# A change to a kernel

A Trainium2 kernel in raw Bass. Each change is traced through the code before it is run; then its result is given, and at the end why.

## The inputs

From the reference program:

~~~python
D_MODEL = 2048
BATCH = 1
SEQ = 512
DEPTH = 1
DEC_BATCH = 8
DEC_SEQ = 4
PAST_LEN = 2048
PAGE_SIZE = 128
MIX_WIDTH = D_MODEL
NSA_HEAD_DIM = 64
NSA_HEADS = (3 * MIX_WIDTH // 4) // NSA_HEAD_DIM
NSA_KV_HEADS = 4
NSA_GROUP = NSA_HEADS // NSA_KV_HEADS
CMP_STRIDE = 16
CMP_LEN = 2 * CMP_STRIDE
SEL_LEN = 64
SEL_TOP_N = 16
NSA_WINDOW = 512
DIL_HEAD_DIM = 128
DIL_CONFIGS = ((128, 1), (512, 4), (2048, 16))
DIL_GROUPS = len(DIL_CONFIGS)
DIL_HEADS = (MIX_WIDTH // 4) // DIL_HEAD_DIM
N_ATT_HEADS = NSA_HEADS + DIL_GROUPS * DIL_HEADS
NUM_BUCKETS = 32
MAX_DISTANCE = 128
N_EXPERT_GROUPS = 4
EXPERTS_PER_GROUP = 4
N_EXPERTS = N_EXPERT_GROUPS * EXPERTS_PER_GROUP
TOP_K_EXPERT = 2
D_EXPERT = D_MODEL // 8
Q_BLOCK = 128
ALPHA = (2 * DEPTH) ** 0.25
BETA = (8 * DEPTH) ** -0.25
IN_Q_NSA = NSA_HEADS * NSA_HEAD_DIM
IN_KV_NSA = 6 * NSA_KV_HEADS * NSA_HEAD_DIM
IN_GATE = NSA_HEADS * 3
IN_DIL = DIL_GROUPS * DIL_HEADS * DIL_HEAD_DIM
NEG = -1e30
TINY = 1e-30
~~~

The reference program's inputs, by name, type and shape:

~~~text
x_prompt: float32 [1, 512, 2048]
x_sample: float32 [8, 4, 2048]
cache_nsa: float32 [1, 160, 128, 4, 4, 64]
cache_nsa_win: float32 [1, 8, 512, 2, 4, 64]
cache_dil0: float32 [1, 8, 128, 2, 4, 128]
cache_dil1: float32 [1, 8, 512, 2, 4, 128]
cache_dil2: float32 [1, 8, 2048, 2, 4, 128]
page_table: int32 [8, 16]
c_prompt: float32 [1, 2048]
c_sample: float32 [8, 2048]
rel_bias: float32 [32, 36]
w_ada: float32 [1, 2048, 12288]
b_ada: float32 [1, 12288]
w_in: float32 [1, 2048, 7752]
cmp_pool: float32 [1, 2, 32, 4]
w_o: float32 [1, 2048, 2048]
ln_g: float32 [1, 2, 2048]
ln_b: float32 [1, 2, 2048]
w_router_group: float32 [1, 2048, 4]
b_router_group: float32 [1, 4]
w_router_expert: float32 [1, 2048, 16]
b_router_expert: float32 [1, 16]
w_gate_up: float32 [1, 16, 2048, 512]
w_down: float32 [1, 16, 256, 2048]
~~~

## The kernel

This version passes the check below. Parts that the changes do not touch are left out, as marked.

~~~python
import math
from contextlib import ExitStack
import numpy as np
import concourse.bass as bass
from concourse import mybir
F32 = mybir.dt.float32
U32 = mybir.dt.uint32
I32 = mybir.dt.int32
ALU = mybir.AluOpType
ACT = mybir.ActivationFunctionType
AX = mybir.AxisListType
P = 128
D = 2048
KT = D // P
SEQ = 512
DB, DS = 8, 4
NS = DB * DS
TOK = SEQ + NS
TT = [(t * P, min(P, TOK - t * P)) for t in range((TOK + P - 1) // P)]
NTT = len(TT)
PAST = 2048
PAGE = 128
N_PAGES = PAST // PAGE
HD, NH, KV, G = 64, 24, 4, 6
DHD, DH, NG = 128, 4, 3
# ... lines 26 to 32 left out
C_DV = C_DK + NG * DH * DHD
COLS = C_DV + NG * DH * DHD
BLK = 512
NBLK = (COLS + BLK - 1) // BLK
LASTW = COLS - (NBLK - 1) * BLK
NE, DE = 16, 256
# ... lines 39 to 45 stand in the diff
NEG = -1e30
TINY = 1e-30
FORCED = 1e4
EPS = 1e-5
R_NSA = 1023
# ... lines 51 to 66 left out
def shape_tables():
# ... lines 68 to 117 left out
    tabs["real"] = (row < TOK).astype(np.float32)
    pair = np.stack([row, TOK + row], 1) + 1.0
    tabs["pair_no"] = np.where(row[:, None, :] < TOK, pair, 0.0).reshape(P, 2 * NTT).astype(np.float32)
    steps = np.concatenate([i(P), i(NE), HOME + GR * i(14)])
    tabs["steps"] = np.broadcast_to(steps, (P, P + NE + 14)).astype(np.float32).copy()
    tabs["first"] = np.broadcast_to(np.arange(16, 0, -1), (P, 16)).astype(np.float32).copy()
    return tabs
class Prog:
    def __init__(self, nc, ins, outs):
        self.nc, self.i, self.o = nc, ins, outs
        self.ctx = ExitStack()
        self.phase = None
        self.ring = self.sb("ring", [P, 4, 8, BLK])
        self.xt = self.sb("xt", [P, KT, TOK])
        self.ident = self.sb("ident_sb", [P, P])
        self.dilT = self.sb("dilT", [P, DH, NS])
# ... lines 134 to 139 stand in the diff
        self.tab_out = self.sem("tab_out")
        self.last_in = self.sem("last_in")
        self.pairs_in = [self.sem(f"pairs_in{t}") for t in range(4)]
        self.router_in = self.sem("router_in")
        self.mods_out = self.sem("mods_out")
        self.banks = [self.ctx.enter_context(nc.psum_tensor(f"bank{i}", [P, 512], F32)) for i in range(8)]
        self.proj = nc.dram_tensor("proj", [TOK, COLS], F32).ap()
        self.modd = nc.dram_tensor("modd", [9, 4 * D], F32).ap()
        self.mods = nc.dram_tensor("mods", [NS, 4 * D], F32).ap()
        self.od = nc.dram_tensor("od", [NG, SEQ, DH, 130], F32).ap()
        self.x1d = nc.dram_tensor("x1d", [TOK, D], F32).ap()
        self.hd = nc.dram_tensor("hd", [TOK, D], F32).ap()
        self.pairs = nc.dram_tensor("pairs", [2 * TOK, D], F32).ap()
# ... lines 153 to 155 left out
    def sb(self, name, shape, dt=F32, ctx=None):
        return (ctx or self.ctx).enter_context(self.nc.sbuf_tensor(name, shape, dt))
    def sem(self, name, ctx=None):
        sem = self.nc.alloc_semaphore(name)
        if ctx is not None:
            if self.phase is not ctx:
                self.phase, own = ctx, []
                self.own = own
                ctx.callback(self.nc.all_engine_barrier)
                ctx.callback(lambda: self.nc.clear_and_free_semaphores(own))
            self.own.append(sem)
        return sem
    def load_half(self, eng, slot, w, row0, col0, width=BLK, wait=None):
        if wait is not None:
            eng.wait_ge(self.ring_used, wait)
        src = w[row0:row0 + 8 * P, bass.ds(col0, width)].rearrange("(t p) c -> p t c", p=P)
        eng.dma_start(self.ring[:, slot, :, 0:width], src).then_inc(self.ring_full[slot], 16)
def load_ada(R, eng, w_ada, b, kp, slot, wait):
    if wait is not None:
        eng.wait_ge(R.ring_used, wait)
    src = w_ada[2 * kp * P:2 * (kp + 1) * P, bass.ds(b * D, D)].rearrange("(t p) c -> p t c", p=P)
    eng.dma_start(R.ring[:, slot, :, :].rearrange("p (t k) c -> p t (k c)", t=2), src).then_inc(R.ring_full[slot], 16)
def ada_product(pe, R, ct, bank, kp, slot):
    for t in range(2):
        for j in range(4):
            last = pe.matmul(bank[32 * j:32 * j + 32, :], ct[:, 2 * kp + t, :], R.ring[:, slot, 4 * t + j, :],
                             start=(kp == 0 and t == 0), stop=(kp == 7 and t == 1))
    last.then_inc(R.ring_used, 1)
def phase_ada(R, M, w_ada, w_in, rown, rowd, tblq, work):
    nc, I = R.nc, R.i
    NB = ADA_FIRST
    CB = 2 * KT // 4
    mod, ct = M["mod"], M["ct"]
    with ExitStack() as ctx:
# ... lines 190 to 207 left out
        mod_done = R.sem("mod_done", ctx)
# ... lines 209 to 211 left out
        block = ctx.enter_context(nc.Block())
        ps_mod, ps_x, ps_b = R.banks[0:2], R.banks[2:4], R.banks[4:6]
        NC = (B_COLS + 511) // 512
        bw = [min(512, B_COLS - 512 * c) for c in range(NC)]
        @block.sync
# ... lines 217 to 226 stand in the diff
                eng.dma_start(ohs[:, c % 2, :, 0:bw[c]], I["oh_smp"].rearrange("p (q c) -> p q c", q=DS)[:, :, 512 * c:512 * c + bw[c]]).then_inc(oh_in[c % 2], 16)
            spread_bias_rows(R, rown, rowd, eng)
            eng.dma_start(cs[0:1, :], I["c_prompt"]).then_inc(c_in, 16)
            eng.dma_start(cs[1:9, :], I["c_sample"]).then_inc(c_in, 16)
            eng.dma_start(R.ident[:, :], I["ident"]).then_inc(id_in, 16)
            for t, (t0, n) in enumerate(TT):
                if t >= 2:
                    eng.wait_ge(xT_ps, 4 * (t - 1))
                src = I["x_prompt"][0, t0:t0 + n, :] if t < 4 else I["x_sample"].rearrange("b q d -> (b q) d")
# ... lines 236 to 245 left out
            for j in range(4):
                src = I["b_ada"].rearrange("a (b j c) -> a j b c", b=6, j=4)[:, j]
                eng.dma_start(mod[32 * j:32 * j + 9, :, :], src.to_broadcast([9, 6, BLK])).then_inc(b_in, 16)
            eng.wait_ge(R.tab_out, 32)
        @block.scalar
        def _(act):
            act.wait_ge(c_in, 32)
            act.activation(cs[:, :], cs[:, :], ACT.Silu).then_inc(silu_done, 1)
            for t, (t0, n) in enumerate(TT):
                for j in range(4):
                    u = 4 * t + j
                    act.wait_ge(xT_ps, u + 1)
                    act.activation(R.xt[:, 4 * j:4 * j + 4, t0:t0 + n],
                                   ps_x[u % 2][:, 0:4 * n].rearrange("p (k n) -> p k n", n=n), ACT.Copy).then_inc(xT_done, 1)
        @block.tensor
        def _(pe):
# ... lines 262 to 267 left out
            def x_transposes(t, j):
                t0, n = TT[t]
# ... lines 270 to 284 left out
            for n in range(8 * NB):
                if 3 <= n < 3 + 2 * NC and n % 2:
                    sample_bias((n - 3) // 2)
                pe.wait_ge(R.ring_full[n % 4], 16 * (n // 4) + 16)
# ... lines 289 to 293 left out
            pe.wait_ge(mod_done, NB)
# ... lines 295 to 299 left out
        def _(dve):
            def modulation(b):
                dve.wait_ge(R.ring_used, 8 * b + 8)
                dve.tensor_tensor(mod[:, b, :], ps_mod[b][:, :], mod[:, b, :], ALU.add).then_inc(mod_done, 1)
            dve.memset(ct[:, :, :], 0.0).then_inc(ct_zero, 1)
            dve.memset(mod[:, :, :], 0.0).then_inc(ct_zero, 1)
            dve.wait_ge(ct_ps, 1)
            dve.wait_ge(ct_zero, 2)
            dve.tensor_copy(ct[:, :, 0:9], ps_mod[0][:, 0:9 * KT].rearrange("p (k n) -> p k n", n=9)).then_inc(ct_ready, 1)
# ... lines 309 to 314 left out
            for b in range(1, NB):
                modulation(b)
# ... lines 317 to 319 left out
            def cols_of(b):
                return modt[:, b * KT:(b + 1) * KT, :].rearrange("p (j c) r -> p j c r", j=4)
# ... lines 322 to 325 left out
            for k in range(KT):
                dve.tensor_scalar(R.xt[:, k, 0:SEQ], R.xt[:, k, 0:SEQ], modt[:, KT + k, 0:1], modt[:, k, 0:1],
                                  ALU.mult, ALU.add)
            for w in range(2):
                dve.tensor_copy(sc_s[:, w, :, :].rearrange("p k (b q) -> p k b q", q=DS),
                                modt[:, w * KT:(w + 1) * KT, 1:9].unsqueeze(3).to_broadcast([P, KT, DB, DS])).then_inc(sc_done, 1)
            xs = R.xt[:, :, SEQ:TOK]
            dve.wait_ge(sc_done, 2)
# ... lines 334 to 451 stand in the diff
def phase_bias_rows(R, rown, rowd, tblq, w_ada, work):
    nc, I = R.nc, R.i
    with ExitStack() as ctx:
        rowid = R.sb("rowid_sb", [P, 1], ctx=ctx)
# ... lines 456 to 532 left out
def phase_nsa_prompt(R, W, w_o):
    nc, I = R.nc, R.i
# ... lines 535 to 539 left out
    with ExitStack() as ctx:
        ring = R.ring[:, :, :, :].rearrange("p a b c -> p (a b c)")
# ... lines 542 to 583 left out
        def _(eng):
# ... lines 585 to 590 left out
            eng.dma_start(gn.rearrange("p (t c) -> p t c", t=4), R.proj[0:SEQ, C_GATE:C_GATE + 72].rearrange("(t p) c -> p t c", p=P)).then_inc(s["gate_in"], 16)
            for p in range(NPAIR):
                if p >= 2:
                    eng.wait_ge(s["psB" if p > 2 else "c_ps"], 6 * (p - 3) + 1 if p > 2 else 1)
                eng.dma_start(qn[p % 2], R.proj[0:SEQ, p * P:(p + 1) * P].rearrange("(t p) c -> p t c", p=P)).then_inc(s[f"q_in{p % 2}"], 16)
# ... lines 596 to 606 left out
        def _(pe):
# ... lines 608 to 637 left out
            def scores(n):
# ... lines 639 to 647 left out
                for k in ((0, 1) if kind is None else (kind,)):
                    c0 = 0 if kind is not None else P * (i + 1) * k
# ... lines 650 to 703 left out
            def values(p, x):
                kv = p // 3
                if x == 0:
                    pe.wait_ge(s["eA"], evA(6 * p + 6))
                    pe.wait_ge(s["eB"], evB(6 * p + 6))
                    if p >= 2:
                        pe.wait_ge(s["o_done"], p - 1)
                    for h in range(2):
                        at = slice(32 * h, 32 * h + 31)
                        pe.matmul(ps_o[p % 2][64 * h:64 * h + 64, :], vc[at, kv, :], ecT[p % 2][at, :], start=True, stop=False, skip_group_check=True)
                    return
                for k, kt in (((0, 2), (1, 2)), ((0, 1), (0, 3)), ((1, 1), (1, 3)), ((0, 0),), ((1, 0),))[x - 1]:
                    for h in range(2):
                        last = pe.matmul(ps_o[p % 2][64 * h:64 * h + 64, kt * P:SEQ], vn[:, k, kt, kv * HD:kv * HD + HD],
                                         eT[p % 2][:, h, k, 4 * kt:10 + kt:3, :], start=False, stop=(x == 5), skip_group_check=True)
                if x == 5:
                    last.then_inc(s["pv"], 1)
# ... lines 721 to 734 left out
        def _(dve):
# ... lines 736 to 752 left out
            def add_bias(n):
                p, t = n // 6, n % 6
                i, kind = ROW[t]
                w, c0 = P * (i + 1), 384 - P * i
# ... lines 757 to 895 left out
def copy_old_rows(R, eng, b):
    I, O = R.i, R.o
    eng.dma_start(flat_rows(O[5], b, 0, 508, 16), flat_rows(I["cache_nsa_win"], b, 4, 512, 16)).then_inc(R.copied, 16)
    for g, (win, a) in enumerate(((128, 16), (512, 32), (2048, 128))):
        eng.dma_start(flat_rows(O[7 + 2 * g], b, 0, win - 4, a), flat_rows(I[f"cache_dil{g}"], b, 4, win, a)).then_inc(R.copied, 16)
def copy_late(R, eng, part):
    I, O = R.i, R.o
    last = DB - 1
# ... lines 904 to 915 left out
        for kv, c0 in enumerate((C_DK, C_DV)):
# ... lines 917 to 941 left out
    nc, I = R.nc, R.i
# ... lines 943 to 1102 left out
def merge_weights(dve, m, lse, w, tot, ready, wait_act, chain):
# ... lines 1104 to 1112 left out
    for g in range(NG):
        ins = dve.tensor_tensor(w[:, g], lse[:, g], tot, ALU.subtract)
# ... lines 1115 to 1119 left out
    for g in range(NG):
        ins = dve.tensor_tensor(w[:, g], w[:, g], tot, ALU.mult)
    link(ins)
    return step[0]
def phase_dil_merge(R):
    nc = R.nc
    with ExitStack() as ctx:
# ... lines 1127 to 1155 left out
        def _(dve):
            n = merge_weights(dve, oc[:, :, :, 128], lse[:, :, :], w[:, :, :], tot[:, :], s["dve"],
                              lambda k: dve.wait_ge(s["act"], k), s["chain"])
            for g in range(NG):
                ins = dve.tensor_tensor(oc[:, g, :, 0:DHD], oc[:, g, :, 0:DHD], w[:, g, :].unsqueeze(2).to_broadcast([P, 16, DHD]), ALU.mult)
# ... lines 1161 to 1168 left out
S_SEL, S_SNEW, S_WIN, S_WNEW, S_CMP = 0, PAST, PAST + NS, PAST + NS + 512, PAST + 2 * NS + 512
# ... lines 1170 to 1173 left out
    eng.indirect_dma_start(out=pages[:, g, :], out_offset=None, in_=R.i["cache_nsa"].rearrange("l n t a h d -> (l n t) (a h d)"),
                           in_offset=bass.IndirectOffsetOnAxis(ap=at, axis=0)).then_inc(done[g // 4], 16)
def gather_even_pages(R, eng, pages, g0, g1):
    for g in range(g0, g1):
        gather_page(R, eng, pages, g, R.idx_all[:, g:g + 1], R.even_pages)
def phase_nsa_sample(R, even_pages):
    nc, I = R.nc, R.i
    with ExitStack() as ctx:
        ring = R.ring[:, :, :, :].rearrange("p a b c -> p (a b c)")
        xt = R.xt[:, :, :].rearrange("p a b -> p (a b)")
# ... lines 1184 to 1218 left out
        CK = ("sel0", "cmp", "sel1", "sel2", "sel3", "win")
        CR = 64
        done = lambda n: n + 1 + CR
        b0, kt_b, s_b, sm, pt_b = B[0], B[1:3], B[3:5], B[5], B[6:8]
        width = lambda k: P - 1 if CK[k] == "cmp" else 512
        PT = [("cmp", S_CMP, P - 1), ("win", S_WIN, 512), ("winn", S_WNEW, NS)] + \
             [(f"sel{c}", 512 * c, 512) for c in range(4)] + [("seln", S_SNEW, NS)]
        with nc.Block() as block:
# ... lines 1227 to 1244 left out
            def _(eng):
                for pr in range(2):
                    for par in range(2):
                        c0 = (2 * pr + par) * G * HD
# ... lines 1249 to 1265 left out
            def _(pe):
# ... lines 1267 to 1320 left out
                def transpose_p(it, bb, x):
                    r = 8 * (2 * it + bb) + x
                    name, c0, n = PT[x]
# ... lines 1324 to 1333 left out
                def values(it, bb, x, first, end):
                    r = 8 * (2 * it + bb) + x
                    name, c0, n = PT[x]
                    if name not in ("winn", "seln"):
                        pe.wait_ge(s["pt_ready"], done(r + 1 if name in ("win", "sel3") else r))
                    for t in range((n + P - 1) // P):
                        w = min(P, n - t * P)
                        for kv in range(KV):
                            if name == "cmp":
                                v = kcn[0:P - 1, 256 + 64 * kv:320 + 64 * kv]
                            elif name == "win":
                                v = win[bb][:, t, 256 + 64 * kv:320 + 64 * kv]
                            elif name == "winn" or name == "seln":
                                v = skv[:, 5 if name == "winn" else 3, 64 * kv:64 * kv + 64]
                            else:
                                v = pages[bb][:, 4 * int(name[3]) + t, 768 + 64 * kv:832 + 64 * kv]
                            last = pe.matmul(sm[32 * kv:32 * kv + 32, 256:320], pts[x % 2][0:w, t * P + 32 * kv:t * P + 32 * kv + 32], v,
                                             start=(first and t == 0), stop=(end and (t + 1) * P >= n))
                    return last
# ... lines 1353 to 1590 left out
def phase_dil_sample(R):
    nc, I = R.nc, R.i
# ... lines 1593 to 1596 left out
    with ExitStack() as ctx:
        xt = R.xt[:, :, :].rearrange("p a b -> p (a b)")
# ... lines 1599 to 1616 left out
        st = {n: R.sb("d_" + n, [P, NG], ctx=ctx) for n in ("m", "nm", "den", "lse", "w", "rd")}
# ... lines 1618 to 1748 left out
        def _(dve):
# ... lines 1750 to 1803 left out
            for g in range(NG):
                ins = dve.tensor_scalar(e[:, g, :], e[:, g, :], st["w"][:, g:g + 1], None, ALU.mult)
# ... lines 1806 to 1816 left out
def wo_quarters(pe, R, slot, nb, half):
    for k in range(8):
        for j in range(4):
            last = pe.matmul(R.banks[7][32 * j:32 * j + 32, nb * P:(nb + 1) * P], R.xt[:, 8 * half + k, SEQ:TOK],
                             R.ring[:, slot, k, P * j:P * j + P], start=(half == 0 and k == 0), stop=(half == 1 and k == 7),
                             skip_group_check=True)
# ... lines 1823 to 1825 left out
def phase_wo_norm(R, W, w_o, first, next_loads):
    nc, I = R.nc, R.i
    NB = D // BLK
    HALF = D // 2
    xs_rows = I["x_sample"].rearrange("b q d -> (b q) d")
    with ExitStack() as ctx:
# ... lines 1832 to 1886 left out
        def _(pe):
            def product(u, t, nb, free):
                sl = 2 * (nb % 2)
                if u >= 5:
                    pe.wait_ge(s["evac"], u - 4)
                for k in range(KT):
                    mm = pe.matmul(u_bank[u % 5][:, :], R.xt[:, k, t * P:(t + 1) * P], R.ring[:, sl + k // 8, k % 8, :],
                                   start=(k == 0), stop=(k == KT - 1))
                    if free and k % 8 == 7:
                        mm.then_inc(R.ring_used, 1)
                return mm
# ... lines 1898 to 1907 left out
            def logits(t, ready, count):
                t0, n = TT[t]
# ... lines 1910 to 1912 left out
                for k in range(KT):
                    last = pe.matmul(R.banks[7][0:n, 20 * t:20 * t + 20], R.xt[:, k, t0:t0 + n], W["wr"][:, k, :], start=(k == 0), stop=(k == KT - 1),
                                     skip_group_check=True)
                return last
            for u in range(2 * NB):
# ... lines 1918 to 1922 left out
                if t == 1:
                    for half in range(2):
                        mm = wo_quarters(pe, R, 2 * (nb % 2) + half, nb, half)
                        mm.then_inc(R.ring_used, 1)
            for u in range(2 * NB, 4 * NB):
# ... lines 1928 to 1933 left out
                mm = product(u, t, nb, t == 3)
# ... lines 1935 to 1959 left out
        def _(dve):
            dve.memset(eps[:, :], EPS).then_inc(s["eps"], 1)
            def evac(u, t, nb):
# ... lines 1963 to 2118 left out
def pair_views(R):
    ring = R.ring[:, :, :, :].rearrange("p a b c -> p (a b c)")
# ... lines 2121 to 2139 left out
        for n, src in (("lng", "ln_g"), ("lnb", "ln_b")):
            eng.dma_start(four("f" + n)[q], R.i[src][0, 1:2, :].rearrange("t (n j c) -> j t n c", j=4, c=P)[j].to_broadcast([NS, D // BLK, P])).then_inc(R.last_in, 16)
def phase_last_norm(R, W, outs):
    nc, I = R.nc, R.i
    NB = D // BLK
# ... lines 2145 to 2278 left out
def phase_router(R, W):
    nc, I = R.nc, R.i
    BIG = 1e30
    NP = 2 * NTT
    with ExitStack() as ctx:
        lg = R.sb("lg", [P, NTT, 20], ctx=ctx)
        br, first, before, real, pair_no, steps = (W[n] for n in ("br", "first", "before", "real", "pair_no", "steps"))
# ... lines 2286 to 2294 left out
        extra, home = (R.sb(f"rt_e{i}", [P, 16], ctx=ctx) for i in range(2))
# ... lines 2296 to 2301 left out
        prod = R.sb("rt_prod", [P, 2, NTT, 16], ctx=ctx)
# ... lines 2303 to 2469 left out
def phase_experts(R, W, w_gu, w_dn, first):
# ... lines 2471 to 2474 left out
    with ExitStack() as ctx:
# ... lines 2476 to 2486 left out
        def slot(n, c):
# ... lines 2488 to 2500 left out
        def _(eng):
            eng.wait_ge(R.mods_out, 16)
            for j in range(NE):
                for half in range(2 if j >= 2 else 0):
                    eng.wait_ge(R.ring_used, gu_done(j - 2) - 1 + half)
                    sl = 2 * (j % 2) + half
                    eng.dma_start(R.ring[:, sl, :, :], w_gu[j].rearrange("(p t) c -> p t c", p=P)[:, 8 * half:8 * half + 8, :]).then_inc(R.ring_full[sl], 16)
# ... lines 2508 to 2510 left out
            eng.wait_ge(R.ring_used, gu_done(NE - 1))
# ... lines 2512 to 2514 left out
            for t, f in enumerate(pair_views(R)):
                for i in range(2):
                    eng.dma_start(f[i], R.pairs[i * TOK + t * P:i * TOK + (t + 1) * P, :]).then_inc(R.pairs_in[t], 16)
        @block.gpsimd
        def _(eng):
            def gather(j):
                if j >= 2:
                    eng.wait_ge(s["hsT_ps"], 4 * (j - 2) + 4)
                eng.indirect_dma_start(out=hs[j % 2][:, :], out_offset=None, in_=R.hd,
                                       in_offset=bass.IndirectOffsetOnAxis(ap=own[:, 0, j:j + 1], axis=0),
                                       bounds_check=TOK - 1, oob_is_err=False).then_inc(s[f"hs_in{j % 2}"], 16)
            def scatter(j):
                eng.wait_ge(s["y_done"], 4 * j + 4)
                eng.indirect_dma_start(out=R.pairs, out_offset=bass.IndirectOffsetOnAxis(ap=own[:, 1, j:j + 1], axis=0),
                                       in_=y[j % 2][:, :], in_offset=None,
                                       bounds_check=2 * TOK - 1, oob_is_err=False).then_inc(s[f"y_out{j % 2}"], 16)
# ... lines 2531 to 2538 left out
            def near(j):
                for q in range(2):
                    if j:
                        eng.wait_ge(R.ring_used, gu_done(j - 1) - 1 + q)
# ... lines 2543 to 2546 left out
            def far(n):
                x, r = n // 3, n % 3
                if n < 2:
                    eng.wait_ge(R.ring_used, gu_done(NE - 1))
# ... lines 2551 to 2587 left out
        def _(pe):
# ... lines 2589 to 2600 left out
            def gate_up(j, half):
# ... lines 2602 to 2605 left out
                if j < NE:
                    pe.wait_ge(R.ring_full[2 * (j % 2) + half], 16 * (first + j // 2) + 16)
# ... lines 2608 to 2611 left out
                    last.then_inc(R.ring_used, 1)
# ... lines 2613 to 2662 left out
        def _(act):
            for j in range(NGT):
# ... lines 2665 to 2671 left out
                act.activation(hidT[j % 2][:, :, :].rearrange("p f r -> p (f r)"), x_bank[:, 0:2 * P], ACT.Copy).then_inc(s["hidT_done"], 1)
                if j >= 2:
                    act.wait_ge(s[f"y_out{j % 2}"], 16 * (j // 2))
                for c in range(4):
                    act.wait_ge(s["dn"], 4 * j + c + 1)
                    act.activation(y[j % 2][:, c * BLK:(c + 1) * BLK], d_bank[c][:, :], ACT.Copy).then_inc(s["y_done"], 1)
        @block.vector
        def _(dve):
            def evac(j, g):
# ... lines 2681 to 2684 left out
            for g in range(4):
                evac(0, g)
            for j in range(NGT):
                if j + 1 < NGT:
                    evac(j + 1, 0)
                    evac(j + 1, 1)
                dve.wait_ge(s["silu"], j + 1)
                if j >= 2:
                    dve.wait_ge(s["hidT_ps"], j - 1)
                dve.tensor_tensor(hid[j % 2][:, :], sg[j % 2][:, :], gu_bank[:, DE:2 * DE], ALU.mult).then_inc(s["hid"], 1)
                if j + 1 < NGT:
                    evac(j + 1, 2)
                    evac(j + 1, 3)
# ... lines 2698 to 2705 stand in the diff
            eng.wait_ge(R.ring_used, wait + s)
            src = w_gu[s // 2].rearrange("(p t) c -> p t c", p=P)[:, 8 * (s % 2):8 * (s % 2) + 8, :]
            eng.dma_start(R.ring[:, s, :, :], src).then_inc(R.ring_full[s], 16)
    with R.ctx:
        with ExitStack() as c2:
# ... lines 2711 to 2714 left out
            even_pages = R.sb("even_pages", [P, N_PAGES, 1024], ctx=c1)
            with ExitStack() as c:
                M = {"mod": R.sb("mod", [P, 6, BLK], ctx=c), "ct": R.sb("ct", [P, KT, 32], ctx=c)}
                with ExitStack() as c0:
                    rown = R.sb("rown", [NH, R_NSA], ctx=c0)
                    rowd = R.sb("rowd", [DH, NG, R_DIL], ctx=c0)
                    tblq = R.sb("tblq", [NBKT + 1, DS, P], ctx=c0)
# ... lines 2722 to 2733 stand in the diff
            phase_dil_prompt(R)
            phase_dil_merge(R)
            W = {"tab_view": lambda h: hankel(R.rown, h, W_NSA)}
            phase_nsa_prompt(R, W, w_o)
        with ExitStack() as c:
            W = {"gw": R.sb("gw", [P, 2, NTT], ctx=c), "own": R.sb("own", [P, 2, NGT], U32, ctx=c), "gidx": R.sb("gidx", [P, 2, NGR], U32, ctx=c),
                 "didx": R.sb("didx", [P, NGR], U32, ctx=c)}
            with ExitStack() as c3:
                W.update({n: R.sb("rt_" + n, shape, ctx=c3) for n, shape in (("wr", [P, KT, 20]), ("br", [P, 20]), ("first", [P, 16]), ("before", [P, P]),
                                                                              ("real", [P, NTT]), ("pair_no", [P, 2 * NTT]), ("steps", [P, P + NE + 14]))})
                phase_wo_norm(R, W, w_o, wo_at, load_gu)
                phase_router(R, W)
            W["wd"] = R.sb("wd", [P, 2, 2, D], ctx=c)
            W["gwd"] = R.sb("gwd", [P, 2, D], ctx=c)
            W["n2_lng"] = R.sb("n2_lng", [P, D], ctx=c)
# ... lines 2749 to 2754 left out
def kernel(**inputs):
# ... lines 2756 to 2760 left out
    arrays, ins = {}, {}
    for name, a in {**inputs, **shape_tables()}.items():
        a = _np.ascontiguousarray(a)
        arrays[f"in_{name}"] = a
        ins[name] = nc.dram_tensor(f"in_{name}", a.shape, _mybir.dt.from_np(a.dtype), kind="ExternalInput").ap()
# ... lines 2766 to 2769 left out
~~~

## The check

Each version is built for the chip and then run in the instruction-level simulator with its race detector on. The run must end, and the outputs must be finite and agree with the reference within bounds. A version can fail by a data race, a semaphore race, a deadlock, NaN or inf, wrong values, a read of memory that it has not written, or a refusal by the build. The simulator fills memory that was never written with NaN and refuses most reads of bytes that still belong to an earlier tile. The race detector takes semaphore waits and drains, with what follows from them, as order. Queue order serves between TensorE's matmuls and transposes, except in the row-tile case below; on another engine it does not order a compute instruction's write after an earlier compute instruction's read, whatever the distance. It also counts as data races, when nothing orders them, two engines on one PSUM bank and 32-partition quadrant, reads included; two matmuls from different row tiles of one tiling mode into one bank and quadrant; and two Pool instructions in which different Q7 cores both read or both write the same 16 partitions, the cores being counted from each operand's start partition. A wait on an engine's compute instruction covers its earlier compute instructions. Most reads of SBUF or PSUM bytes last written under another tensor's name are refused, padding included.

## Change 1, to the kernel above

~~~diff
--- before.py
+++ after.py
@@ -39,7 +39,7 @@
 HOME, GR = 96, 32
 NGR = 28
 NFAR = (NGR - NE) // 4
-PAGES_FIRST = 13
+PAGES_FIRST = 10
 ADA_FIRST = 2
 NGT = NE + NFAR
 ALPHA = 2 ** 0.25
@@ -134,6 +134,10 @@
         self.nsaT = self.xt[:, 12, 0:12 * NS].rearrange("p (k t) -> p k t", k=12)
         self.ring_full = [self.sem(f"ring_full{s}") for s in range(4)]
         self.ring_used = self.sem("ring_used")
+        self.upper_in = self.sem("upper_in")
+        self.lower_in = [self.sem(f"lower_in{i}") for i in range(2)]
+        self.narrow_in = self.sem("narrow_in")
+        self.ada_in = [self.sem(f"ada_in{i}") for i in range(2)]
         self.even_pages = [self.sem(f"even_pages{c}") for c in range(4)]
         self.copied = self.sem("copied")
         self.copied_late = self.sem("copied_late")
@@ -217,10 +221,15 @@
         def _(eng):
             for n in range(4, 8 * NB):
                 load_ada(R, eng, w_ada, n // 8, n % 8, n % 4, n - 3)
-            for s in range(2):
-                R.load_half(eng, s, w_in, s * 8 * P, 0, wait=8 * NB - 3 + s)
-            for s in range(2, 4):
-                load_ada(R, eng, w_ada, NB, s - 2, s, 8 * NB - 3 + s)
+            eng.wait_ge(R.ring_used, 8 * NB - 3)
+            load_narrow(R, eng, w_in)
+            eng.wait_ge(R.ring_used, 8 * NB - 2)
+            for p in range(2):
+                load_ada_rows(R, eng, w_ada, p)
+            eng.wait_ge(R.ring_used, 8 * NB - 1)
+            load_upper(R, eng, w_in, 1)
+            eng.wait_ge(R.ring_used, 8 * NB)
+            load_lower(R, eng, w_in, 1)
         @block.gpsimd
         def _(eng):
             def one_hots(c):
@@ -334,118 +343,271 @@
             dve.tensor_tensor(xs, xs, sc_s[:, 1, :, :], ALU.mult).then_inc(sc_done, 1)
             dve.wait_ge(sc_done, 3)
             dve.tensor_tensor(xs, xs, sc_s[:, 0, :, :], ALU.add)
-def sample_quarters(pe, R, lhs, k0, slot, width, start, stop):
-    q = width // 4
-    for k in range(8):
-        for j in range(4):
-            last = pe.matmul(R.banks[NTT - 1][32 * j:32 * j + 32, 0:q], lhs[:, k0 + k, SEQ:TOK], R.ring[:, slot, k, q * j:q * j + q],
-                             start=(start and k == 0), stop=(stop and k == 7))
-    return last
-def store_quarters(eng, out, stage, nb, width, stored):
+UPPER, LOWER, ADA = 2, (0, 3), 1
+def narrow_view(R):
+    return R.ring[:, LOWER[0], :, :].rearrange("p k c -> p (k c)")[:, 0:KT * LASTW].rearrange("p (k c) -> p k c", c=LASTW)
+def load_narrow(R, eng, w_in):
+    src = w_in[:, (NBLK - 1) * BLK:COLS].rearrange("(t p) c -> p t c", p=P)
+    eng.dma_start(narrow_view(R), src).then_inc(R.narrow_in, 16)
+def load_upper(R, eng, w_in, it):
+    src = w_in[0:D // 2, (it - 1) * BLK:it * BLK].rearrange("(t p) c -> p t c", p=P)
+    eng.dma_start(R.ring[:, UPPER, :, :], src).then_inc(R.upper_in, 16)
+def load_lower(R, eng, w_in, it):
+    src = w_in[D // 2:D, (it - 1) * BLK:it * BLK].rearrange("(t p) c -> p t c", p=P)
+    eng.dma_start(R.ring[:, LOWER[it % 2], :, :], src).then_inc(R.lower_in[it % 2], 16)
+def load_ada_rows(R, eng, w_ada, p):
+    b, kc = ADA_FIRST + p // KT, p % KT
+    eng.dma_start(R.ring[:, ADA, 4 * (p % 2):4 * (p % 2) + 4, :].rearrange("p k c -> p (k c)"),
+                  w_ada[kc * P:(kc + 1) * P, b * D:(b + 1) * D]).then_inc(R.ada_in[p % 2], 16)
+def store_quarters(eng, out, stage, col0, width, stored):
     q = width // 4
     for j in range(4):
-        eng.dma_start(out[SEQ:TOK, bass.ds(nb * BLK + q * j, q)], stage[32 * j:32 * j + 32, 0:q]).then_inc(stored, 16)
-def phase_proj(R, M, w_ada, w_in, first, beside, even_pages):
+        eng.dma_start(out[SEQ:TOK, col0 + q * j:col0 + q * j + q], stage[32 * j:32 * j + 32, 0:q]).then_inc(stored, 16)
+def phase_proj(R, M, w_ada, w_in, beside, even_pages):
     nc = R.nc
-    NB = 6 - ADA_FIRST
+    NPC = (6 - ADA_FIRST) * KT
+    HB = BLK // 2
     mod, ct = M["mod"], M["ct"]
+    pieces = {0: []}
+    for it in range(1, NBLK):
+        p0 = sum(len(x) for x in pieces.values())
+        pieces[it] = list(range(p0, p0 + (5 if it <= NPC - 4 * (NBLK - 1) else 4)))
     with ExitStack() as ctx:
-        stage = [even_pages[:, PAGES_FIRST:N_PAGES, :].rearrange("p g c -> p (g c)")[:, 0:NTT * BLK].rearrange("p (t c) -> p t c", c=BLK),
-                 R.sb("proj_stage", [P, NTT, BLK], ctx=ctx)]
-        done = R.sem("proj_done", ctx)
-        evac = R.sem("proj_evac", ctx)
-        mod_done = R.sem("proj_mod_done", ctx)
+        ep = even_pages[:, :, :].rearrange("p g c -> p (g c)")
+        T1, T2, T3, T4 = (ep[:, 2048 * a:2048 * a + 2048].rearrange("p (k c) -> p k c", c=HB) for a in (0, 1, 2, 5))
+        S1, S2, S4 = (ep[:, 2048 * a:2048 * a + 2048].rearrange("p (k q n) -> p k q n", k=8, q=2) for a in (3, 4, 6))
+        xq = R.xt[:, :, 0:SEQ].rearrange("p k (q i n) -> p k q i n", q=2, i=2)
+        A11, A12, A21, A22 = xq[:, 0:8, :, 0, :], xq[:, 8:16, :, 0, :], xq[:, 0:8, :, 1, :], xq[:, 8:16, :, 1, :]
+        S3 = A21
+        extra = R.sb("proj_stage", [P, 2048 + 2 * P], ctx=ctx)
+        stage = [ep[:, 14336:16384].rearrange("p (t c) -> p t c", c=BLK), extra[:, 0:2048].rearrange("p (t c) -> p t c", c=BLK)]
+        smp = [extra[:, 2048 + P * a:2048 + P * a + P] for a in range(2)]
+        prod = R.sem("pj_prod", ctx)
+        ada_used = R.sem("pj_ada_used", ctx)
+        copied = R.sem("pj_copied", ctx)
+        summed = R.sem("pj_summed", ctx)
+        s_made = R.sem("pj_s_made", ctx)
+        mod_done = R.sem("pj_mod_done", ctx)
         modd_out = R.sem("modd_out", ctx)
-        stored = [R.sem(f"proj_out{i}", ctx) for i in range(2 * NTT)]
-        stage_free = R.sem("proj_stage_free", ctx)
+        stored = [[R.sem(f"pj_out{a}{t}", ctx) for t in range(NTT)] for a in range(2)]
+        stage_free = R.sem("pj_stage_free", ctx)
         block = ctx.enter_context(nc.Block())
-        mod_bank = R.banks[5:7]
-        def rounds(eng, body):
-            with eng.Fori(0, NB - 1) as b:
-                for r in range(4):
-                    body(b, r, BLK)
-            for r in range(4):
-                body(NB - 1, r, BLK if r < 3 else LASTW)
+        bank = [[R.banks[3 * q + i] for i in range(3)] for q in range(2)]
+        smp_bank, mod_bank = R.banks[6], R.banks[7]
+        upper = R.ring[:, UPPER, :, :]
+        B11, B12 = upper[:, :, 0:HB], upper[:, :, HB:BLK]
+        def lower(it, c):
+            return R.ring[:, LOWER[it % 2], :, HB * c:HB * c + HB]
+        def prod_at(it, i):
+            return 15 * it + i
+        def summed_at(it, i):
+            return 10 * it + i
+        def copied_at(it, i):
+            return 9 * it + i
         @block.sync
         def _(eng):
-            def load(b, r, width):
-                it = 4 * b + r
-                used = 4 * (first + it) - 3
-                for s in range(2):
-                    R.load_half(eng, s, w_in, s * 8 * P, it * BLK, width, wait=used + s)
-                for s in range(2, 4):
-                    load_ada(R, eng, w_ada, b + ADA_FIRST, 2 * r + s - 2, s, used + s)
-            for r in range(1, 4):
-                load(0, r, BLK)
-            with eng.Fori(1, NB - 1) as b:
-                for r in range(4):
-                    load(b, r, BLK)
-            for r in range(4):
-                load(NB - 1, r, BLK if r < 3 else LASTW)
+            def load_ada_next(c):
+                if c + 2 < NPC:
+                    eng.wait_ge(ada_used, c + 1)
+                    load_ada_rows(R, eng, w_ada, c + 2)
+            for it in range(1, NBLK):
+                more = it + 1 < NBLK
+                if more:
+                    eng.wait_ge(prod, prod_at(it - 1, 13))
+                    if it >= 2:
+                        eng.wait_ge(summed, summed_at(it - 2, 10))
+                    load_lower(R, eng, w_in, it + 1)
+                load_ada_next(pieces[it][0])
+                if more:
+                    eng.wait_ge(prod, prod_at(it, 5))
+                    eng.wait_ge(summed, summed_at(it - 1, 7))
+                    load_upper(R, eng, w_in, it + 1)
+                for c in pieces[it][1:]:
+                    load_ada_next(c)
         @block.tensor
         def _(pe):
-            def body(b, r, width):
-                it = 4 * b + r
-                for s in range(2):
-                    pe.wait_ge(R.ring_full[s], 16 * (first + it) + 16)
-                    for t, (t0, n) in enumerate(TT):
-                        if s == 0:
-                            pe.wait_ge(evac, NTT * it + t + 1)
-                        if t == NTT - 1:
-                            mm = sample_quarters(pe, R, R.xt, 8 * s, s, width, s == 0, s == 1)
-                            break
-                        for k in range(8):
-                            mm = pe.matmul(R.banks[t][0:n, 0:width], R.xt[:, 8 * s + k, t0:t0 + n], R.ring[:, s, k, 0:width],
-                                           start=(s == 0 and k == 0), stop=(s == 1 and k == 7))
-                        if s == 1:
-                            mm.then_inc(done, 1)
-                    mm.then_inc(R.ring_used, 1)
-                if r == 0:
-                    pe.wait_ge(mod_done, b + 1)
-                for s in range(2, 4):
-                    pe.wait_ge(R.ring_full[s], 16 * (first + it) + 16)
-                    ada_product(pe, R, ct, mod_bank[0], 2 * r + s - 2, s)
-            pe.sem_inc(evac, NTT)
-            pe.sem_inc(mod_done, 1)
-            rounds(pe, body)
+            def ada(c):
+                kc = c % KT
+                if kc == 0 and c > 0:
+                    pe.wait_ge(mod_done, c // KT)
+                pe.wait_ge(R.ada_in[c % 2], 16 * (c // 2) + 16)
+                for j in range(4):
+                    last = pe.matmul(mod_bank[32 * j:32 * j + 32, :], ct[:, kc, :], R.ring[:, ADA, 4 * (c % 2) + j, :], start=(kc == 0), stop=(kc == KT - 1))
+                last.then_inc(ada_used, 1)
+            def product(q, i, a, b, start):
+                for k in range(8):
+                    last = pe.matmul(bank[q][i][:, 0:HB], a[:, k, q, :], b[:, k, :], start=(start and k == 0), stop=(k == 7), skip_group_check=True)
+                last.then_inc(prod, 1)
+            pe.wait_ge(R.narrow_in, 16)
+            w = narrow_view(R)
+            for t in range(4):
+                for k in range(KT):
+                    last = pe.matmul(R.banks[t][:, 0:LASTW], R.xt[:, k, t * P:(t + 1) * P], w[:, k, :], start=(k == 0), stop=(k == KT - 1))
+                last.then_inc(prod, 1)
+            n = LASTW // 4
+            for k in range(KT):
+                for j in range(4):
+                    last = pe.matmul(smp_bank[32 * j:32 * j + 32, 0:n], R.xt[:, k, SEQ:TOK], w[:, k, n * j:n * j + n], start=(k == 0), stop=(k == KT - 1))
+            last.then_inc(prod, 11)
+            for it in range(1, NBLK):
+                beside_ada = list(pieces[it])
+                pe.wait_ge(R.upper_in, 16 * it)
+                for q in range(2):
+                    pe.wait_ge(copied, copied_at(it - 1, 8 + q))
+                    product(q, 0, A11, B11, True)
+                ada(beside_ada.pop(0))
+                pe.wait_ge(R.lower_in[it % 2], 16 * ((it + 1) // 2))
+                for q in range(2):
+                    pe.wait_ge(summed, summed_at(it - 1, 1 + q))
+                    product(q, 1, A12, lower(it, 0), True)
+                for k in range(KT):
+                    w = upper if k < 8 else R.ring[:, LOWER[it % 2], :, :]
+                    for j in range(4):
+                        last = pe.matmul(smp_bank[32 * j:32 * j + 32, 0:P], R.xt[:, k, SEQ:TOK], w[:, k % 8, P * j:P * j + P], start=(k == 0), stop=(k == KT - 1))
+                last.then_inc(prod, 1)
+                ada(beside_ada.pop(0))
+                if it == 1:
+                    pe.wait_ge(s_made, 4)
+                pe.wait_ge(summed, summed_at(it - 1, 3))
+                for q in range(2):
+                    pe.wait_ge(summed, summed_at(it - 1, 8 + q))
+                    product(q, 2, S1, T1, True)
+                pe.wait_ge(summed, summed_at(it - 1, 6))
+                for q in range(2):
+                    pe.wait_ge(copied, copied_at(it, 1 + q))
+                    product(q, 0, S2, T2, False)
+                ada(beside_ada.pop(0))
+                pe.wait_ge(summed, summed_at(it - 1, 7))
+                for q in range(2):
+                    pe.wait_ge(copied, copied_at(it, 6 + q))
+                    product(q, 0, S3, T3, False)
+                if len(beside_ada) == 2:
+                    ada(beside_ada.pop(0))
+                for q in range(2):
+                    pe.wait_ge(copied, copied_at(it, 4 + q))
+                    product(q, 2, S4, lower(it, 1), False)
+                ada(beside_ada.pop(0))
+                pe.wait_ge(summed, summed_at(it - 1, 10))
+                for q in range(2):
+                    pe.wait_ge(summed, summed_at(it, 4 + q))
+                    product(q, 0, A22, T4, False)
         @block.scalar
         def _(act):
-            def body(b, r, width):
-                it = 4 * b + r
+            act.wait_ge(stage_free, 1)
+            for t in range(4):
+                act.wait_ge(prod, t + 1)
+                act.activation(stage[0][:, t, 0:LASTW], R.banks[t][:, 0:LASTW], ACT.Copy).then_inc(copied, 1)
+            act.wait_ge(prod, prod_at(0, 15))
+            act.activation(smp[0][:, 0:LASTW // 4], smp_bank[:, 0:LASTW // 4], ACT.Copy).then_inc(copied, 5)
+            for it in range(1, NBLK):
+                st = stage[it % 2]
                 act.wait_ge(stage_free, it + 1)
-                for t, (t0, n) in enumerate(TT):
-                    w_ = width
-                    if t < NTT - 1:
-                        act.wait_ge(done, (NTT - 1) * it + t + 1)
-                    else:
-                        act.wait_ge(R.ring_used, 4 * (first + it) + 2)
-                        n, w_ = P, width // 4
-                    act.activation(stage[r % 2][0:n, t, 0:w_], R.banks[t][0:n, 0:w_], ACT.Copy).then_inc(evac, 1)
-            rounds(act, body)
+                for q in range(2):
+                    act.wait_ge(prod, prod_at(it, 1 + q))
+                    act.activation(st[:, 2 * q, 0:HB], bank[q][0][:, 0:HB], ACT.Copy).then_inc(copied, 1)
+                act.wait_ge(prod, prod_at(it, 5))
+                act.activation(smp[it % 2][:, :], smp_bank[:, 0:P], ACT.Copy).then_inc(copied, 1)
+                for q in range(2):
+                    act.wait_ge(prod, prod_at(it, 6 + q))
+                    act.activation(st[:, 2 * q + 1, HB:BLK], bank[q][2][:, 0:HB], ACT.Copy).then_inc(copied, 1)
+                for q in range(2):
+                    act.wait_ge(prod, prod_at(it, 8 + q))
+                    act.activation(st[:, 2 * q, HB:BLK], bank[q][0][:, 0:HB], ACT.Copy).then_inc(copied, 1)
+                for q in range(2):
+                    act.wait_ge(prod, prod_at(it, 14 + q))
+                    act.activation(st[:, 2 * q + 1, 0:HB], bank[q][0][:, 0:HB], ACT.Copy).then_inc(copied, 1)
         @block.vector
         def _(dve):
-            with dve.Fori(0, NB) as b:
-                dve.wait_ge(R.ring_used, 4 * first + 16 * b + 16)
-                cols = mod[:, bass.ds(b + ADA_FIRST, 1), :].rearrange("p a c -> p (a c)")
-                dve.tensor_tensor(cols, mod_bank[0][:, :], cols, ALU.add).then_inc(mod_done, 1)
+            def modulation(b):
+                dve.wait_ge(ada_used, KT * b + KT)
+                cols = mod[:, b + ADA_FIRST, :]
+                dve.tensor_tensor(cols, mod_bank[:, :], cols, ALU.add).then_inc(mod_done, 1)
+            def make_T1(it, n):
+                dve.wait_ge(R.upper_in, 16 * it)
+                dve.tensor_tensor(T1, B12, B11, ALU.subtract).then_inc(summed, n)
+            def make_T2(it, n):
+                dve.wait_ge(R.lower_in[it % 2], 16 * ((it + 1) // 2))
+                dve.wait_ge(summed, summed_at(it - 1, 3))
+                dve.tensor_tensor(T2, lower(it, 1), T1, ALU.subtract).then_inc(summed, n)
+            def make_T3(it, n):
+                dve.tensor_tensor(T3, lower(it, 1), B12, ALU.subtract).then_inc(summed, n)
+            def make_T4(it, n):
+                dve.wait_ge(summed, summed_at(it - 1, 6))
+                dve.tensor_tensor(T4, lower(it, 0), T2, ALU.subtract).then_inc(summed, n)
+            dve.tensor_tensor(S1, A21, A22, ALU.add).then_inc(s_made, 1)
+            make_T1(1, 3)
+            dve.wait_ge(s_made, 1)
+            dve.tensor_tensor(S2, S1, A11, ALU.subtract).then_inc(s_made, 1)
+            make_T2(1, 3)
+            make_T3(1, 1)
+            dve.wait_ge(s_made, 2)
+            dve.tensor_tensor(S4, A12, S2, ALU.subtract).then_inc(s_made, 1)
+            make_T4(1, 3)
+            dve.wait_ge(prod, 4)
+            dve.tensor_tensor(S3, A11, A21, ALU.subtract).then_inc(s_made, 1)
+            for it in range(1, NBLK):
+                st = stage[it % 2]
+                more = it + 1 < NBLK
+                if pieces[it][0] % KT == 0 and pieces[it][0] > 0:
+                    modulation(pieces[it][0] // KT - 1)
+                for q in range(2):
+                    dve.wait_ge(prod, prod_at(it, 3 + q))
+                    dve.wait_ge(copied, copied_at(it, 1 + q))
+                    dve.tensor_tensor(st[:, 2 * q, 0:HB], st[:, 2 * q, 0:HB], bank[q][1][:, 0:HB], ALU.add).then_inc(summed, 1 if more or q == 0 else 2)
+                if pieces[it][1] % KT == 0:
+                    modulation(pieces[it][1] // KT - 1)
+                dve.wait_ge(prod, prod_at(it, 7))
+                if more:
+                    make_T1(it + 1, 1)
+                for q in range(2):
+                    dve.wait_ge(prod, prod_at(it, 10 + q))
+                    dve.wait_ge(copied, copied_at(it, 4 + q))
+                    c22 = st[:, 2 * q + 1, HB:BLK]
+                    dve.tensor_tensor(c22, c22, bank[q][0][:, 0:HB], ALU.add).then_inc(summed, 1 if more or q == 0 else 3)
+                if more:
+                    make_T2(it + 1, 1)
+                    make_T3(it + 1, 1)
+                for q in range(2):
+                    dve.wait_ge(prod, prod_at(it, 12 + q))
+                    dve.wait_ge(copied, copied_at(it, 6 + q))
+                    c12 = st[:, 2 * q, HB:BLK]
+                    dve.tensor_tensor(c12, c12, bank[q][2][:, 0:HB], ALU.add).then_inc(summed, 1)
+                if more:
+                    dve.wait_ge(prod, prod_at(it, 15))
+                    make_T4(it + 1, 1)
+            modulation(NPC // KT - 1)
         @block.gpsimd
         def _(eng):
-            def body(b, r, width):
-                it = 4 * b + r
-                for t, (t0, n) in enumerate(TT):
-                    eng.wait_ge(evac, NTT * it + t + 1 + NTT)
-                    out = stored[(r % 2) * NTT + t]
-                    if t == NTT - 1:
-                        store_quarters(eng, R.proj, stage[r % 2][:, t, :], it, width, out)
-                        break
-                    eng.dma_start(R.proj[t0:t0 + n, bass.ds(it * BLK, width)], stage[r % 2][0:n, t, 0:width]).then_inc(out, 16)
+            def all_stored(it):
                 for t in range(NTT):
-                    eng.wait_ge(stored[(r % 2) * NTT + t], (32 * b + 16 * (r // 2) + 16) * (4 if t == NTT - 1 else 1))
+                    eng.wait_ge(stored[it % 2][t], (64 if t == NTT - 1 else 16) * (it // 2 + 1))
                 eng.sem_inc(stage_free, 1)
-                beside(eng, b, r)
             eng.sem_inc(stage_free, 2)
-            rounds(eng, body)
-            eng.wait_ge(mod_done, NB + 1)
+            c0 = (NBLK - 1) * BLK
+            for t in range(4):
+                eng.wait_ge(copied, t + 1)
+                eng.dma_start(R.proj[t * P:(t + 1) * P, c0:COLS], stage[0][:, t, 0:LASTW]).then_inc(stored[0][t], 16)
+            eng.wait_ge(copied, copied_at(0, 9))
+            store_quarters(eng, R.proj, smp[0], c0, LASTW, stored[0][NTT - 1])
+            all_stored(0)
+            for it in range(1, NBLK):
+                st, out, c0 = stage[it % 2], stored[it % 2], (it - 1) * BLK
+                eng.wait_ge(copied, copied_at(it, 3))
+                store_quarters(eng, R.proj, smp[it % 2], c0, BLK, out[NTT - 1])
+                if it == NBLK - 1:
+                    eng.wait_ge(prod, prod_at(it, 11))
+                    eng.wait_ge(summed, summed_at(it - 1, 10))
+                    gather_even_pages(R, eng, even_pages, 0, PAGES_FIRST)
+                for q in range(2):
+                    eng.wait_ge(summed, summed_at(it, 8 + q))
+                    eng.dma_start(R.proj[2 * q * P:2 * q * P + P, c0:c0 + BLK], st[:, 2 * q, :]).then_inc(out[2 * q], 16)
+                for q in range(2):
+                    eng.wait_ge(copied, copied_at(it, 8 + q))
+                    eng.wait_ge(summed, summed_at(it, 4 + q))
+                    eng.dma_start(R.proj[2 * q * P + P:2 * q * P + 2 * P, c0:c0 + BLK], st[:, 2 * q + 1, :]).then_inc(out[2 * q + 1], 16)
+                all_stored(it)
+                beside(eng, it)
+            eng.wait_ge(mod_done, NPC // KT)
             for j in range(4):
                 eng.dma_start(R.modd.rearrange("r (b j c) -> j r b c", b=4, j=4)[j], mod[32 * j:32 * j + 9, ADA_FIRST:6, :]).then_inc(modd_out, 16)
             eng.wait_ge(modd_out, 64)
@@ -2698,8 +2860,7 @@
 def build(nc, ins, outs):
     R = Prog(nc, ins, outs)
     w_in, w_o, w_gu, w_dn = ins["w_in"][0], ins["w_o"][0], ins["w_gate_up"][0], ins["w_down"][0]
-    proj_at = ADA_FIRST * 2
-    wo_at = proj_at + NBLK
+    wo_at = ADA_FIRST * 2
     gu_at = wo_at + D // BLK
     def load_gu(eng, wait):
         for s in range(4):
@@ -2722,12 +2883,10 @@
                     work = even_pages[:, :, :].rearrange("p g c -> p (g c)")
                     phase_bias_rows(R, rown, rowd, tblq, ins["w_ada"][0], work)
                     phase_ada(R, M, ins["w_ada"][0], w_in, rown, rowd, tblq, work)
-                def beside(eng, b, r):
-                    if r == 0 or r == 2 and not isinstance(b, int):
-                        copy_old_rows(R, eng, 2 * b + r // 2)
-                    if r == 0 and isinstance(b, int):
-                        gather_even_pages(R, eng, even_pages, 0, PAGES_FIRST)
-                phase_proj(R, M, ins["w_ada"][0], w_in, proj_at, beside, even_pages)
+                def beside(eng, it):
+                    if it % 2 and it < NBLK - 1:
+                        copy_old_rows(R, eng, it // 2)
+                phase_proj(R, M, ins["w_ada"][0], w_in, beside, even_pages)
             phase_nsa_sample(R, even_pages)
             c1.close()
             phase_dil_sample(R)
~~~

### Trace

1. Hunks in order.
- `PAGES_FIRST` goes 13 to 10.
- Six semaphores are added: `upper_in`, `lower_in[2]`, `narrow_in`, `ada_in[2]`.
- The tail of the `phase_ada` sync queue now loads slot 0 (narrow), slot 1 (two ada pieces), slot 2 (upper) and slot 3 (lower).
- `phase_proj` becomes a seven-product block scheme. S and T tiles sit in `even_pages`, S3 sits over A21 in `R.xt`, and banks 0-5 hold products, 6 the sample, 7 the modulation. Its semaphores include `prod`, `copied`, `summed`, `s_made`, `ada_used`, `stage_free`, `stored`.
- `build`: `wo_at = ADA_FIRST * 2`, with a new `beside`.

2. Constants. The inputs give 1536+1536+72+3*1536 = 7752 columns, so `NBLK`=16 and `LASTW`=72. The narrow view takes 16*72=1152 of slot 0's 4096 floats. `NPC`=64. `it <= 64-60` gives five pieces for it=1..4 and four for 5..15, which is 64.

3. Algebra. Bank 0 gets A11·B11, then +S2·T2, then +S3·T3, then +A22·T4 with T4=B21-T2. Bank 1 has A12·B21. Bank 2 has S1·T1, then +S4·B22. C11 = P1+P2. C12 = (P1+S2T2)+(S1T1+S4B22). C22 = S1T1+(P1+S2T2+S3T3). C21 = P1+S2T2+S3T3+A22(B21-T2). With S1=A21+A22, S2=S1-A11, S3=A11-A21, S4=A12-S2, T1=B12-B11, T2=B22-T1, T3=B22-B12, these are the Winograd identities, signs included. Index `q i n` puts A1x on token tiles 0, 2 and A2x on 1, 3; the stores use `2*q*P` and `2*q*P + P` with stage 2q and 2q+1. They match.

4. Do the counts hold? `prod`: it=0 gives 4+11=15; later P1 1,2; P2 3,4; sample 5; P5 6,7; P6 8,9; P7 10,11; P3 12,13; P4 14,15. `copied`: 4+5=9; later 1,2 / 3 / 4,5 / 6,7 / 8,9. `summed`: the start gives 3, 6, 7, 10; a middle trip gives C11 1,2; T1 3; C22 4,5; T2 6; T3 7; C12 8,9; T4 10. The last trip gives 1, 3, 4, 7, 8, 9. All waits at it=15 (4, 5, 8, 9) are met by the intended instruction or a later one.

5. Increments of 3, 5 and 11 on compute instructions: the Trainium skill's overview says compute semaphores increment by 1. The old code raised by `NTT` only through `sem_inc`. No printed line shows a refusal of a larger value on an engine instruction, so this stays a small H risk. As counts they are ordered, since each of these semaphores is raised by one engine, and only on its compute instructions.

6. Are the ring slots free? In `phase_ada`, `ring_used` 13, 14, 15, 16 frees slots 0, 1, 2, 3 in the order loaded. In the loop, `load_lower(it+1)` overwrites it-1's slot. PE's last read there is P3, `prod_at(it-1,13)`. The last DVE read is T4(it-1), `summed_at(it-2,10)`. Both are awaited. For it=1 the slot holds the narrow weights and `prod`>=13 is reached only at 15. `load_upper(it+1)` waits for the sample (5) and T3(it) = `summed_at(it-1,7)`; T1 is earlier. Ada halves wait for `ada_used` c+1. DMA semaphores never hold two loads at once: each next load follows a consumer that waited for the previous one.

7. PSUM. Bank 0: P1(it) waits `copied_at(it-1,8+q)`, P6 waits copied 1+q, P7 waits copied 6+q, and P4 waits summed 4+q, the DVE read. Bank 1: summed 1+q. Bank 2: P5 waits summed 8+q, P3 waits copied 4+q. The narrow banks 0-3: `copied`>=8 is met only by the +5, after all four copies. Bank 6: the earlier copy 3 is covered by copied 8. Bank 7: ada at c=16, 32, 48 waits `mod_done`. Accumulation with `start=False` finds bits set by P1's start matmul over the same columns.

8. Modulation placement. Piece 16 is `pieces[4][1]`, 32 is `pieces[8][0]`, 48 is `pieces[12][0]`; DVE has a call at each of those places and one at the end, 4 in all. At it=4 DVE waits `ada_used` 16, whose piece 15 runs after P1(4); PE's ada(16) comes after the sample, and DVE needs only P2 and copies before it. No cycle.

9. Same-engine hazards on DVE. T1(it+1) overwrites what T2(it) read: T4(it) already waited `summed_at(it-1,6)`. T2(it+1) overwrites what T4(it) read: `make_T2` waits `summed_at(it,3)`, above `summed_at(it-1,10)`. T3(it+1) needs P7 done: prod 11 is awaited. T4(it+1) needs P4: prod 15. S2, S4 and T4 wait for their producers. S3 written over A21: the S1 read is covered by `s_made` 1, the narrow reads by `prod` 4, and PE waits `s_made` 4 before using any S. Later iterations read only A11, A12, A22, S3 and sample columns of `xt`.

10. Stage. ACT waits `stage_free` it+1, meaning stores 0..it-2 have landed; `stored` adds 16, or 64 for the quarters, per use, all awaited. DVE adds wait for the ACT copy. Tile 2q is sent after summed 8+q, tile 2q+1 after copied 8+q and summed 4+q. Sample `smp` uses the same gate.

11. Page gathers. Pages 0-9 cover T1, T2, T3, S1, S2; T4 is pages 10-11, S4 12-13, stage 14-15. At it=15 the gather waits prod 11 (PE done with T1, T2, T3, S1, S2) and `summed_at(14,10)` (DVE done with T1 and T2). `s_made` is ordered through PE. Closed. The gather of the remaining pages is in left-out lines, as is the other use of `PAGES_FIRST`.

12. Deadlock. At trip it, sync needs prod 13 of it-1, then ada first piece (after P1), then sample 5, for which `lower_in` was issued a trip before. T1(it+1) needs upper(it+1), which needs only the sample. Piece c needs the load released by c-2; c-2 precedes it on PE. PE P4 needs T4(it), made in the previous trip. It all moves.

13. Operands. S tensors use three free dims; the Trainium skill gives tensor_tensor three 3-D patterns beside the partition count. Inputs start at partition 0, with at most one PSUM input. `proj_stage` shrinks from 10240 to 9216 bytes.

14. Outside: `ring_full` stands at 64 and `ring_used` at 16 afterwards, matching `wo_at`=4. `beside` calls rows 0..6 at it=1,3..13, as before. Prompt selection has 8 blocks of 64 against top 16, and sample rows keep a plain product, so Winograd rounding hardly reaches selections.

15. Weighing: no fault found. The riskiest new access is the gather over T and S pages in the last trip, closed by `eng.wait_ge(prod, prod_at(it, 11))` with `summed_at(it - 1, 10)`; next is the in-place S3, closed by `dve.wait_ge(prod, 4)`. Remaining doubt: large compute increments, and rounding in router choices. The forecast is a pass.

Verdict before the run: it passes the check (chance of passing: 84 in 100).

### Result

The version passed the check. It also gave the right result on a Trainium2 chip.

## Why change 1 passed

A near version failed with a data race:

~~~text
RaceCondition: Single-core race (core 0)
WRITE(even_pages) without proper synchronization with prior op READ(even_pages) which is DVE instruction #195, but this WRITE is only synchronized with DVE instructions through #194. The current op is SDMA packets on SWDGE queue 0 (qPoolDynamic) engines 0,1,2,3,4,5,6,7,8,9,10,11,12,13,14,15 (#175 on engine 0).
Prior Instruction I-4960 : DVE TensorTensor wait:S[pj_summed]>=146 out=[dt.float32@even_pages_set+10240:[[16384, 128], [1, 2048]]] in=[dt.float32@ring_set+12288:[[16384, 128], [512, 8], [1, 256]], dt.float32@even_pages_set+2048:[[16384, 128], [1, 2048]]] op=AluOpType.subtract  update:S[pj_summed]++1
[cut]
~~~

From that version to this one:

~~~diff
--- before.py
+++ after.py
@@ -554,5 +554,5 @@
                     dve.wait_ge(prod, prod_at(it, 3 + q))
                     dve.wait_ge(copied, copied_at(it, 1 + q))
-                    dve.tensor_tensor(st[:, 2 * q, 0:HB], st[:, 2 * q, 0:HB], bank[q][1][:, 0:HB], ALU.add).then_inc(summed, 1)
+                    dve.tensor_tensor(st[:, 2 * q, 0:HB], st[:, 2 * q, 0:HB], bank[q][1][:, 0:HB], ALU.add).then_inc(summed, 1 if more or q == 0 else 2)
                 if pieces[it][1] % KT == 0:
                     modulation(pieces[it][1] // KT - 1)
@@ -560,16 +560,12 @@
                 if more:
                     make_T1(it + 1, 1)
-                else:
-                    dve.sem_inc(summed, 1)
                 for q in range(2):
                     dve.wait_ge(prod, prod_at(it, 10 + q))
                     dve.wait_ge(copied, copied_at(it, 4 + q))
                     c22 = st[:, 2 * q + 1, HB:BLK]
-                    dve.tensor_tensor(c22, c22, bank[q][0][:, 0:HB], ALU.add).then_inc(summed, 1)
+                    dve.tensor_tensor(c22, c22, bank[q][0][:, 0:HB], ALU.add).then_inc(summed, 1 if more or q == 0 else 3)
                 if more:
                     make_T2(it + 1, 1)
                     make_T3(it + 1, 1)
-                else:
-                    dve.sem_inc(summed, 2)
                 for q in range(2):
                     dve.wait_ge(prod, prod_at(it, 12 + q))
@@ -601,4 +597,5 @@
                 if it == NBLK - 1:
                     eng.wait_ge(prod, prod_at(it, 11))
+                    eng.wait_ge(summed, summed_at(it - 1, 10))
                     gather_even_pages(R, eng, even_pages, 0, PAGES_FIRST)
                 for q in range(2):
@@ -2864,6 +2861,5 @@
     R = Prog(nc, ins, outs)
     w_in, w_o, w_gu, w_dn = ins["w_in"][0], ins["w_o"][0], ins["w_gate_up"][0], ins["w_down"][0]
-    proj_at = ADA_FIRST * 2
-    wo_at = proj_at
+    wo_at = ADA_FIRST * 2
     gu_at = wo_at + D // BLK
     def load_gu(eng, wait):
~~~

The tightest place is the last trip, where `gather_even_pages(R, eng, even_pages, 0, PAGES_FIRST)` overwrites pages 0 to 9. They hold T1, T2, T3, S1 and S2.

`eng.wait_ge(prod, prod_at(it, 11))` proves that PE has finished its products on those tiles. It does not prove that DVE has. T4(15) is made at the end of trip 14 and reads T2. PE waits for `summed_at(it - 1, 10)` only after its eleventh count of trip 15, before A22·T4. Up to there its waits on trip 14 reach `summed_at(14, 9)` = 149.

The near version lacked `eng.wait_ge(summed, summed_at(it - 1, 10))`. Its message names the pair: a SWDGE write to `even_pages`, and a DVE subtract with output at +10240 (T4), inputs at `ring_set+12288` (slot 3, the odd trip's lower half) and `even_pages_set+2048` (T2), waiting for 146 = 10·14+6. The write was ordered through DVE #194 only; the read is #195.

The added wait asks for 10·14+10 = 150, which T4(15)'s own increment reaches. The rule, from the check's description and the message, is that only semaphore waits or drains, with what follows from them, order a Pool DMA after a DVE read. The run on the chip also gave the right result.

The trace in hindsight. The forecast was right. Step 11 decided it: it paired product count 11 with `summed_at(14,10)`, the exact wait the near version lacked, and step 15 named it as the riskiest access. Step 7 is false in "finds bits set by P1's start matmul": for `bank[q][2]` the start matmul is S1·T1 (P5). Step 12 is false in "which needs only the sample": `load_upper` also waits for `summed_at(it-1, 7)` and stands behind `load_lower` and one ada load on the same queue; none of these closes a cycle. The result settles the doubts of steps 5 and 15: increments of 3, 5 and 11 on compute instructions build and run, and the rounding stays in bounds on these inputs. Step 11 left the later page gathers to left-out lines.

To carry over. When a DMA reuses scratch tiles that one engine consumes and another reads to derive further tiles, check a wait for each reader. Here the PE count did not cover DVE's last read of T2.
